# A change to a kernel

A Trainium2 kernel in Tile. Each change is traced through the code before it is run; then its result is given, and at the end why.

## The inputs

From the reference program:

~~~python
D_MODEL = 1024
BATCH = 1
SEQ = 128
DEPTH = 2
DEC_BATCH = 1
DEC_SEQ = 256
PAST_LEN = 128
GRID_W = 64
N_MIXERS = 2
N_ATTN_LAYERS = (DEPTH + 1) // 2
N_GMLP_LAYERS = DEPTH // 2
N_HEADS = 16
HEAD_DIM = D_MODEL // N_HEADS
NA_ROWS = 8
NA_COLS = 16
Q_BLOCK = 128
CHUNK = 128
GMLP_WIDTH = 2 * D_MODEL
GMLP_GROUPS = 16
GMLP_GROUP_DIM = GMLP_WIDTH // GMLP_GROUPS
FFN_DIM = 2816
CONV_W = 3
EPS = 1e-6
kernel_name = 'hybrid_natten_gmlp_diffusion_step'
_drawn_inputs = setup_inputs
def setup_inputs(seed: int = 0) -> dict:
    key = jax.random.key(seed)
    ks = jax.random.split(key, 24)
    D, E, F, G = D_MODEL, GMLP_WIDTH, FFN_DIM, GMLP_GROUPS
    nrm = jax.random.normal
    return {
        'x_prompt': nrm(ks[0], (BATCH, SEQ, D), jnp.float32),
        'x_sample': nrm(ks[1], (DEC_BATCH, DEC_SEQ, D), jnp.float32),
        'cache_k': nrm(ks[2], (DEC_BATCH, N_ATTN_LAYERS, N_HEADS, PAST_LEN, HEAD_DIM), jnp.float32),
        'cache_v': nrm(ks[3], (DEC_BATCH, N_ATTN_LAYERS, N_HEADS, PAST_LEN, HEAD_DIM), jnp.float32),
        'c': nrm(ks[4], (DEC_BATCH, D), jnp.float32),
        'c_ctx': nrm(ks[5], (D,), jnp.float32),
        'w_ada': nrm(ks[6], (DEPTH, D, 6 * D), jnp.float32) * D ** -0.5,
        'b_ada': nrm(ks[7], (DEPTH, 6 * D), jnp.float32) * 0.01,
        'norm_mix_g': 1.0 + 0.02 * nrm(ks[8], (DEPTH, D), jnp.float32),
        'norm_ffn_g': 1.0 + 0.02 * nrm(ks[9], (DEPTH, D), jnp.float32),
        'norm_final_g': 1.0 + 0.02 * nrm(ks[10], (D,), jnp.float32),
        'w_qkv': nrm(ks[11], (N_ATTN_LAYERS, D, 3 * D), jnp.float32) * D ** -0.5,
        'w_attn_out': nrm(ks[12], (N_ATTN_LAYERS, D, D), jnp.float32) * D ** -0.5,
        'rpb': 0.2 * nrm(ks[13], (N_ATTN_LAYERS, N_HEADS, 2 * NA_ROWS - 1, 2 * NA_COLS - 1), jnp.float32),
        'w_gmlp_in': nrm(ks[14], (N_GMLP_LAYERS, D, 2 * E), jnp.float32) * D ** -0.5,
        'g_gmlp_v': 1.0 + 0.02 * nrm(ks[15], (N_GMLP_LAYERS, E), jnp.float32),
        'w_spatial': nrm(ks[16], (N_GMLP_LAYERS, G, CHUNK, CHUNK), jnp.float32) * CHUNK ** -0.5,
        'b_spatial': 1.0 + 0.01 * nrm(ks[17], (N_GMLP_LAYERS, G, CHUNK), jnp.float32),
        'w_gmlp_out': nrm(ks[18], (N_GMLP_LAYERS, E, D), jnp.float32) * E ** -0.5,
        'w_ffn_up': nrm(ks[19], (DEPTH, D, 2 * F), jnp.float32) * D ** -0.5,
        'w_ffn_conv': nrm(ks[20], (DEPTH, CONV_W, 2 * F), jnp.float32) * CONV_W ** -0.5,
        'b_ffn_conv': 0.01 * nrm(ks[21], (DEPTH, 2 * F), jnp.float32),
        'w_ffn_down': nrm(ks[22], (DEPTH, F, D), jnp.float32) * F ** -0.5,
    }
def setup_inputs(seed=0):
    import zlib
    import numpy as np
    out = dict(_drawn_inputs(seed))
    spreads = {}
    factors = {'norm_mix_g': 3.261,
     'norm_ffn_g': 2.982,
     'norm_final_g': 24.02,
     'rpb': 22.872,
     'g_gmlp_v': 186.898,
     'b_spatial': 200.0,
     'b_ffn_conv': 7.213,
     'cache_k': 8.0,
     'cache_v': 8.0}
    for name, (base, spread) in spreads.items():
        noise = np.random.default_rng([zlib.crc32(name.encode()), seed]).standard_normal(out[name].shape)
        drawn = base * np.exp(spread * noise) if base else spread * noise
        out[name] = __import__('jax').numpy.asarray(drawn.astype(out[name].dtype))
    for name, factor in factors.items():
        out[name] = (out[name] * factor).astype(out[name].dtype)
    return out
~~~

## The kernel

This version passes the check below. Parts that the changes do not touch are left out, as marked.

~~~python
from contextlib import ExitStack
import concourse.bass as bass
import concourse.tile as tile
from concourse import mybir
from concourse.masks import make_identity
from concourse._compat import with_exitstack
F32 = mybir.dt.float32
F32R = mybir.dt.float32r
BF16 = mybir.dt.bfloat16
AF = mybir.ActivationFunctionType
ALU = mybir.AluOpType
AX = mybir.AxisListType
P = 128
D = 1024
KD = D // P
NPR = 128
NSA = 256
NT = NPR + NSA
GROUPS = ((0, 0, NPR), (1, NPR, NT))
HD = 64
NPAIR = 8
E2 = 2048
NG = 16
FF = 2816
KF = FF // P
EPS = 1e-6
FAR = 1e30
SM, CM, GM, SF, CF, GF = range(6)
O_MIXG, O_FFNG, O_FIN, O_GV, O_CW, O_CB = 0, 16, 32, 40, 56, 320
NPRM = 408
ADA_BUFS = 4
@with_exitstack
def backbone(ctx: ExitStack, tc: tile.TileContext, xT_in, cond_in, condr_in, b_ada_in, prm_in,
             ckT_in, cv_in, wsT_in, bs_in, rpb_in, w_ada, w_ada0, w_adaT, w_qk, w_v, w_o, w_gu, w_gv,
             w_gout, w_up, w_down, y_out, skT_out, sv_out):
    nc = tc.nc
    PSUM = bass.MemoryType.PSUM
    cst = ctx.enter_context(tc.tile_pool(name="cst", bufs=1))
    stg = ctx.enter_context(tc.tile_pool(name="stg", bufs=3))
    whp = ctx.enter_context(tc.tile_pool(name="whp", bufs=5))
    wlp = ctx.enter_context(tc.tile_pool(name="wlp", bufs=5))
    adp = ctx.enter_context(tc.tile_pool(name="adp", bufs=ADA_BUFS))
    hp = ctx.enter_context(tc.tile_pool(name="hp", bufs=1))
    tmp = ctx.enter_context(tc.tile_pool(name="tmp", bufs=1))
    ps_mm = ctx.enter_context(tc.tile_pool(name="ps_mm", bufs=3, space=PSUM))
    ps_sc = ctx.enter_context(tc.tile_pool(name="ps_sc", bufs=2, space=PSUM))
    ps_ta = ctx.enter_context(tc.tile_pool(name="ps_ta", bufs=1, space=PSUM))
    ps_tb = ctx.enter_context(tc.tile_pool(name="ps_tb", bufs=1, space=PSUM))
    ps_ad = ctx.enter_context(tc.tile_pool(name="ps_ad", bufs=1, space=PSUM))
    def bank(pool):
        return pool.tile([P, 512], F32, name="bank", tag="bank")
    written = tc.manual_schedule(engines={mybir.EngineType.PE, mybir.EngineType.Activation,
                                          mybir.EngineType.DVE, mybir.EngineType.SP})
    written.__enter__()
    x = [cst.tile([P, NT], F32, name=f"x{k}") for k in range(KD)]
    for k in range(KD):
        (nc.sync, nc.scalar)[k % 2].dma_start(x[k], xT_in[:, k, :])
    cond = cst.tile([P, KD, 2], F32, name="cond")
    nc.gpsimd.dma_start(cond, cond_in)
    b_ada = cst.tile([P, 2, 48], F32, name="b_ada")
    nc.gpsimd.dma_start(b_ada, b_ada_in)
    prm = cst.tile([P, NPRM], F32, name="prm")
    nc.gpsimd.dma_start(prm, prm_in)
    zero = cst.tile([P, 1], F32, name="zero")
    nc.vector.memset(zero, 0.0)
    nc.scalar.activation(zero, zero, AF.Silu)
    fill = cst.tile([P, 512], BF16, name="fill")
    nc.vector.memset(fill, 1.0)
    cond_s = cst.tile([P, KD, 32], F32, name="cond_s")
    nc.vector.memset(cond_s, 0.0)
    ident = cst.tile([P, P], F32, name="ident")
    make_identity(nc, ident)
    ones = cst.tile([P, P], F32, name="ones")
    nc.vector.memset(ones, 1.0)
    mhalf = cst.tile([P, 4], F32, name="mhalf")
    nc.vector.memset(mhalf, -0.5)
    def col(o):
        return prm[:, o:o + 1]
    def load(src, ahead=0):
        a, b = src.shape[1], src.shape[2]
        n = a * b
        st = stg.tile([P, 1024], F32, name="st", tag="st")
        hi = whp.tile([P, 1024], F32R, name="hi", tag="hi")
        nc.sync.dma_start(st[:, :n].rearrange("p (a b) -> p a b", b=b), src)
        lo = wlp.tile([P, 1024], F32R, name="lo", tag="lo")
        with tc.high_priority(ahead):
            nc.scalar.copy(hi[:, :n], st[:, :n])
            nc.vector.tensor_tensor(lo[:, :n], st[:, :n], hi[:, :n].bitcast(F32), ALU.subtract)
        return (hi[:, :n].rearrange("p (a b) -> p a b", b=b),
                lo[:, :n].rearrange("p (a b) -> p a b", b=b))
    def mac(out, a, b, start, stop):
        nc.tensor.matmul(out, a[0], b[0], start=start, stop=False)
        nc.tensor.matmul(out, a[0], b[1], start=False, stop=False)
        nc.tensor.matmul(out, a[1], b[0], start=False, stop=stop)
    def split(hi, lo, src):
        nc.scalar.copy(hi, src)
        nc.vector.tensor_tensor(lo, src, hi.bitcast(F32), ALU.subtract)
    mods = [cst.tile([P, 6, KD, 2], F32, name=f"mod{l}") for l in range(2)]
    def gain(l, pc, ks):
        g = (O_MIXG if pc == CM else O_FFNG) + 8 * l
        n = ks.stop - ks.start
        nc.vector.scalar_tensor_tensor(
            mods[l][:, pc, ks], mods[l][:, pc, ks], 1.0,
            prm[:, g + ks.start:g + ks.stop].unsqueeze(2).to_broadcast([P, n, 2]),
            ALU.add, ALU.mult)
    def ada_load(f):
        w = []
        for hf in range(2):
            st = adp.tile([P, D], F32, name="adw", tag="adw")
            w.append(st.rearrange("p (a b) -> p a b", b=256))
            nc.sync.dma_start(w[hf], w_ada0[f, hf])
        return w
    def ada_products(w):
        pa = bank(ps_ad)
        for kk in range(4):
            for hf in range(2):
                for q in range(2):
                    j = 2 * hf + q
                    nc.tensor.matmul(pa[32 * j:32 * j + 32, 0:P], cond_s[:, 4 * hf + kk, :],
                                     w[hf][:, kk, P * q:P * q + P], start=(kk == 0),
                                     stop=(kk == 3), tile_position=(0, 32 * j))
        sb = tmp.tile([P, 256], F32, name="ada_sb", tag="ada_sb")
        nc.scalar.copy(sb[:, :P], pa[:, :P])
        return sb
    def ada_turned(f, sb, tpool):
        tp = bank(tpool)
        nc.tensor.transpose(tp[:, :P], sb[:, :P], ident)
        t = tp[:, :P].rearrange("p (h q r) -> p h q r", h=2, r=32)
        m = mods[0][:, 0:2, f]
        nc.vector.tensor_tensor(m, t[:, 0, :, 0:2],
                                b_ada[:, 0, 0:16].rearrange("p (q k) -> p q k", q=2)[:, :, f]
                                .unsqueeze(2).to_broadcast([P, 2, 2]), ALU.add)
        nc.vector.tensor_tensor(m, m, t[:, 1, :, 0:2], ALU.add)
        gain(0, CM, slice(f, f + 1))
    class Ada:
        def __init__(self):
            order = [(0, GM), (0, SF), (0, CF)]
            self.todo = [(l, pc, k) for l, pc in order for k in range(KD)]
            self.ready = []
            self.pa = self.done = None
        def load(self, n):
            for _ in range(n):
                if len(self.ready) == ADA_BUFS or not self.todo:
                    return
                l, pc, k = self.todo.pop(0)
                t = adp.tile([P, D], F32, name="adw", tag="adw")
                nc.sync.dma_start(t, w_ada[k * P:(k + 1) * P, (pc - GM) * D:(pc - GM + 1) * D])
                self.ready.append((l, pc, k, t))
        def run(self, n):
            for _ in range(n):
                if not self.ready:
                    self.load(1)
                self.one(*self.ready.pop(0))
        def one(self, l, pc, k, t):
            self.flush()
            if k == 0:
                self.pa = bank(ps_ad)
            for j in range(4):
                nc.tensor.matmul(self.pa[32 * j:32 * j + 32, 0:256], cond_s[:, k, :],
                                 t[:, 256 * j:256 * j + 256], start=(k == 0),
                                 stop=(k == KD - 1), tile_position=(0, 32 * j))
            if k == KD - 1:
                sb = tmp.tile([P, 256], F32, name="ada_sb", tag="ada_sb")
                nc.scalar.copy(sb, self.pa[:, 0:256])
                self.done = (l, pc, sb)
# ... lines 166 to 182 left out
    class AdaV:
        def __init__(self):
            self.cs = self.junk = None
            def both(l, p, q):
                return [(l, pc, k) for k in range(KD) for pc in (p, q)]
            def one(l, p):
                return [(l, p, k) for k in range(KD)]
            self.todo = (both(1, SM, CM)[:8]
                         + [t for k in range(KD) for t in ((0, GF, k), both(1, SM, CM)[8 + k])]
                         + one(1, GM) + both(1, SF, CF) + one(1, GF))
        def start(self, pool):
            self.cs = [pool.tile([P, D], F32, name=f"cs{c}") for c in range(2)]
            self.junk = pool.tile([P, D], BF16, name="junk")
            for c in range(2):
                nc.sync.dma_start(self.cs[c], condr_in[c:c + 1, :].partition_broadcast(P))
                nc.scalar.activation(self.cs[c], self.cs[c], AF.Silu)
        def run(self, n):
            for _ in range(n):
                l, pc, k = self.todo.pop(0)
                t = adp.tile([P, D], F32, name="adw", tag="adw")
                nc.sync.dma_start(t, w_adaT[l, pc, k])
                m = mods[l][:, pc, k]
                for c in range(2):
                    tc.keep_in_program_order(nc.vector.tensor_tensor_reduce(
                        self.junk, t, self.cs[c], 1.0, 0.0, ALU.mult, ALU.add, m[:, c:c + 1]))
                nc.vector.tensor_scalar(m, m, b_ada[:, l, pc * 8 + k:pc * 8 + k + 1], None, ALU.add)
                if pc in (CM, CF):
                    gain(l, pc, slice(k, k + 1))
    ada_v = AdaV()
    def mod(l, pc, k, c):
        return mods[l][:, pc, k, c:c + 1]
    sq = {}
    def square(k, tag="t384"):
        if k == 0:
            sq["acc"] = tmp.tile([P, NT], F32, name="sqacc", tag="sqacc")
            nc.scalar.activation(sq["acc"], x[k], AF.Square)
            return
        t = tmp.tile([P, NT], F32, name="t384", tag=tag, bufs=2 if tag == "t384" else 1)
        nc.scalar.activation(t, x[k], AF.Square)
        if k < KD - 1:
            nc.vector.tensor_tensor(sq["acc"], sq["acc"], t, ALU.add)
        else:
            sq["last"] = t
    def sums(pin=False, between=None):
        ss = bank(ps_tb)
        for i, src in enumerate((sq["acc"], sq["last"])):
            if i and between is not None:
                between()
            for b in range(3):
                mm = nc.tensor.matmul(ss[:, 2 * b:2 * b + 2], src[:, b * P:(b + 1) * P], ones[:, 0:2],
                                 start=(i == 0 and b == 0), stop=(i == 1 and b == 2))
                if pin:
                    tc.keep_in_program_order(mm)
        return ss
    def inverse(ss):
        v = tmp.tile([P, 4], F32, name="rv", tag="rv", bufs=2)
        return rsqrt(ss[:, 0:6].rearrange("p (b c) -> p b c", c=2)[:, :, 0], v[:, 0:3], 1.0 / D)
    def rms():
        return spread(inverse(sums()))
    def spread(r):
        R = bank(ps_tb)
        for b in range(3):
            mm = nc.tensor.matmul(R[:, b * P:(b + 1) * P], r[:, b:b + 1].to_broadcast([P, P]), ident,
                                  start=True, stop=True)
        return R
    def rsqrt(src, v, scale):
        n = v.shape[1]
        nc.vector.tensor_scalar(v, src, scale, EPS, ALU.mult, ALU.add)
        y = tmp.tile([P, 4], F32, name="ry", tag="ry", bufs=2)[:, :n]
        nc.gpsimd.tensor_tensor(y, v, mhalf[:, :n], ALU.pow)
        t = tmp.tile([P, 4], F32, name="rt", tag="rt", bufs=2)[:, :n]
        nc.vector.tensor_tensor(t, y, y, ALU.mult)
        nc.vector.scalar_tensor_tensor(t, t, -0.5, v, ALU.mult, ALU.mult)
        r = tmp.tile([P, 4], F32, name="rr", tag="rr", bufs=2)[:, :n]
        nc.vector.scalar_tensor_tensor(r, t, 1.5, y, ALU.add, ALU.mult)
        return r
    hhi = hp.tile([P, KD, NT + 2], F32R, name="hhi")
    hlo = hp.tile([P, KD, NT + 2], F32R, name="hlo")
    def modulated(l, shift, scale, k, R):
        u = tmp.tile([P, NT], F32, name="t384", tag="t384", bufs=2)
        for c, a, b in GROUPS:
            nc.vector.scalar_tensor_tensor(u[:, a:b], x[k][:, a:b], mod(l, scale, k, c),
                                           R[:, a:b], ALU.mult, ALU.mult)
            nc.scalar.activation(hhi[:, k, a:b], u[:, a:b], AF.Identity,
                                 bias=mod(l, shift, k, c))
            nc.vector.scalar_tensor_tensor(hlo[:, k, a:b], u[:, a:b], mod(l, shift, k, c),
                                           hhi[:, k, a:b].bitcast(F32),
                                           ALU.add, ALU.subtract)
    def early(nxt, k):
        l, shift, scale = nxt
        split(hhi[:, k, NT:], hlo[:, k, NT:], mods[l][:, shift, k])
        for c, a, b in GROUPS:
            g = mod(l, scale, k, c)
            nc.scalar.activation(hhi[:, k, a:b], x[k][:, a:b], AF.Copy, scale=g)
            nc.vector.scalar_tensor_tensor(hlo[:, k, a:b], x[k][:, a:b], g,
                                           hhi[:, k, a:b].bitcast(F32), ALU.mult, ALU.subtract)
    def norm_first(nxt, units):
        w = [load(u) for u in units]
        Rp = rms()
        R = tmp.tile([P, NT], F32, name="R0", tag="R0")
        nc.scalar.copy(R, Rp[:, :NT])
        ps = [bank(q) for q in (ps_mm, ps_mm, ps_sc, ps_ta)[:len(w)]]
        for k in range(KD):
            for wi, p in zip(w, ps):
                mac(p[:, :NT + 2], wsel(wi, k, slice(0, P)), h(k, slice(0, NT + 2)),
                    k == 0, k == KD - 1)
        for k in range(KD):
            modulated(*nxt, k, R)
        return ps, R
    def late(ps, R, wkp):
        t = wkp.tile([P, NT], F32, name="lt", tag="lt")
        c = wkp.tile([P, 2], F32, name="lc", tag="lc")
        nc.vector.tensor_tensor(t, ps[:, :NT], R, ALU.mult)
        nc.vector.tensor_copy(c, ps[:, NT:NT + 2])
        return t, c
    def h(k, s=slice(0, NT)):
        return hhi[:, k, s], hlo[:, k, s]
    def residual(l, gate, m, ps, nxt=None):
        for c, a, b in GROUPS:
            nc.vector.scalar_tensor_tensor(x[m][:, a:b], ps[:, a:b], mod(l, gate, m, c),
                                           x[m][:, a:b], ALU.mult, ALU.add)
        square(m)
        if nxt is not None:
            early(nxt, m)
        if l == 1 and gate == GF:
            nc.scalar.activation(x[m], x[m], AF.Copy, scale=col(O_FIN + m))
    def wsel(w, k, s):
        return w[0][:, k, s], w[1][:, k, s]
    def attention(pool, wkp):
        mask = pool.tile([P, 64], F32, name="mask")
        nc.gpsimd.memset(mask, 0.0)
        for rr in range(2):
            mk = mask[64 * rr:64 * rr + 64]
            nc.gpsimd.affine_select(out=mk[:, 0:48], in_=mk[:, 0:48], pattern=[[1, 48]],
                                    compare_op=ALU.is_ge, fill=FAR, base=8,
                                    channel_multiplier=-1)
            nc.gpsimd.affine_select(out=mk[:, 16:64], in_=mk[:, 16:64], pattern=[[-1, 48]],
                                    compare_op=ALU.is_ge, fill=FAR, base=7 - 16,
                                    channel_multiplier=1)
        V = pool.tile([P, 3, D], F32, name="V")
        cv = pool.tile([P, D], F32, name="cv")
        ohi = [pool.tile([P, NT], F32R, name=f"ohi{t}") for t in range(NPAIR)]
        olo = [pool.tile([P, NT], F32R, name=f"olo{t}") for t in range(NPAIR)]
        acc = [bank(q) for q in (ps_mm, ps_mm, ps_mm, ps_sc, ps_sc, ps_ta)]
        def busy(n):
            for _ in range(n):
                nc.tensor.matmul(acc[4], fill[:, 0:P], fill, start=True, stop=True)
        def v_load(late):
            st = stg.tile([P, 1024], F32, name="st", tag="st")
            if late:
                nc.vector.memset(st[:, 0:1], 0.0)
            return st
        def v_start(k, st):
            nc.sync.dma_start(st, w_v[k])
        def v_split(st, halves=1):
            hi = whp.tile([P, 1024], F32R, name="hi", tag="hi")
            lo = wlp.tile([P, 1024], F32R, name="lo", tag="lo")
            nc.scalar.copy(hi, st)
            return st, hi, lo
        def v_low(w, a, b):
            st, hi, lo = w
            nc.vector.tensor_tensor(lo[:, a:b], st[:, a:b], hi[:, a:b].bitcast(F32), ALU.subtract)
        def shaped(k, R, between=None):
            u = tmp.tile([P, NT], F32, name="t384", tag="t384", bufs=2)
            for c, a, b in GROUPS:
                nc.vector.scalar_tensor_tensor(u[:, a:b], x[k][:, a:b], mod(0, CM, k, c),
                                               R[:, a:b], ALU.mult, ALU.mult)
                nc.scalar.activation(hhi[:, k, a:b], u[:, a:b], AF.Identity, bias=mod(0, SM, k, c))
            if between is not None:
                between()
            for c, a, b in GROUPS:
                nc.vector.scalar_tensor_tensor(hlo[:, k, a:b], u[:, a:b], mod(0, SM, k, c),
                                               hhi[:, k, a:b].bitcast(F32), ALU.add, ALU.subtract)
        aw = {0: ada_load(0)}
        busy(8)
        ss = bank(ps_tb)
        for k in range(KD):
            t = tmp.tile([P, NT], F32, name="t384", tag=("t384", "t384", "R0")[k % 3],
                         bufs=1 if k % 3 == 2 else 2)
            if k % 2:
                nc.vector.tensor_tensor(t, x[k], x[k], ALU.mult)
            else:
                nc.scalar.activation(t, x[k], AF.Square)
            if k == 4:
                nc.scalar.activation(cond_s[:, :, 0:2], cond, AF.Silu)
            for b in range(3):
                nc.tensor.matmul(ss[:, 2 * b:2 * b + 2], t[:, b * P:(b + 1) * P], ones[:, 0:2],
                                 start=(k == 0 and b == 0), stop=(k == KD - 1 and b == 2))
            if k < 6:
                busy(1)
        st = [v_load(True)]
        v_start(0, st[0])
        aw[1] = ada_load(1)
        r = inverse(ss)
        st.append(v_load(True))
        v_start(1, st[1])
        busy(2)
        sb = ada_products(aw.pop(0))
        aw[2] = ada_load(2)
        st.append(v_load(False))
        v_start(2, st[2])
        busy(2)
        ada_turned(0, sb, ps_ta)
        Rp = spread(r)
        w = v_split(st.pop(0))
        R = tmp.tile([P, NT], F32, name="R0", tag="R0")
        shaped(0, Rp, lambda: v_low(w, 0, 512))
        nc.scalar.copy(R, Rp[:, :NT])
        busy(8)
        v_low(w, 512, 1024)
        def v_part(k, w, parts):
            hl = [p.rearrange("p (a b) -> p a b", b=D) for p in w[1:]]
            for half, b in parts:
                mac(acc[3 * half + b], h(k, slice(b * P, (b + 1) * P)),
                    (hl[0][:, 0, 512 * half:512 * half + 512], hl[1][:, 0, 512 * half:512 * half + 512]),
                    k == 0, k == KD - 1)
        def v_out(half):
            for b in range(3):
                (nc.scalar.copy if b != 1 else nc.vector.tensor_copy)(
                    V[:, b, 512 * half:512 * half + 512], acc[3 * half + b])
        parts = [(half, b) for half in range(2) for b in range(3)]
        for k in range(KD - 1):
            v_part(k, w, parts[:1])
            sb = ada_products(aw.pop(k + 1))
            if k + 3 < KD:
                aw[k + 3] = ada_load(k + 3)
                st.append(v_load(False))
                v_start(k + 3, st[-1])
            v_part(k, w, parts[1:2])
            ada_turned(k + 1, sb, ps_tb)
            w2 = v_split(st.pop(0))
            shaped(k + 1, R)
            v_low(w2, 0, 1024)
            v_part(k, w, parts[2:])
            w = w2
        allm = slice(0, P)
        HS = (slice(0, HD), slice(HD, P))
        KPARTS = ((V[:, 1], 0), (cv, 256), (V[:, 2], 512))
        def weights():
            for t in range(NPAIR):
                yield w_qk[1, t]
                yield w_qk[0, t]
            yield from (w_o[m] for m in range(KD))
        coming = weights()
        staged, units = [], []
        def fetch():
            src = next(coming, None)
            if src is None:
                return
            st = stg.tile([P, 1024], F32, name="st", tag="st")
            nc.sync.dma_start(st.rearrange("p (a b) -> p a b", b=P), src)
            staged.append(st)
        def ready():
            st = staged.pop(0)
            hi = whp.tile([P, 1024], F32R, name="hi", tag="hi")
            lo = wlp.tile([P, 1024], F32R, name="lo", tag="lo")
            split(hi, lo, st)
            fetch()
            units.append(tuple(p.rearrange("p (a b) -> p a b", b=P) for p in (hi, lo)))
        def products():
            w, p = units.pop(0), bank(ps_mm)
            for k in range(KD):
                mac(p[:, :NT], wsel(w, k, allm), h(k), k == 0, k == KD - 1)
            return p
        def cache(t):
            kT = wkp.tile([P, 512], F32, name="kT", tag="kT", bufs=1)
            nc.sync.dma_start(kT[:, 256:384], ckT_in[:, t, :])
            return kT
        def keys(t, kT, p):
            nc.scalar.copy(kT[:, 0:256], p[:, 0:256])
            nc.scalar.copy(kT[:, 384:512], p[:, 256:384])
            nc.gpsimd.dma_start(skT_out[:, t, :], kT[:, 0:NPR])
            k = [wkp.tile([P, 512], F32R, name=n, tag=n) for n in ("khi", "klo")]
            split(*k, kT)
            return k
        def queries(p):
            q = [wkp.tile([P, NT], F32R, name=n, tag=n) for n in ("qhi", "qlo")]
            s = -HD ** -0.5
            nc.scalar.activation(q[0], p[:, :NT], AF.Copy, scale=s)
            nc.vector.scalar_tensor_tensor(q[1], p[:, :NT], s, q[0].bitcast(F32), ALU.mult, ALU.subtract)
            return q
        bt = pool.tile([P, 2, 5, P], F32, name="bt")
        nc.gpsimd.memset(bt[:, :, 1], 0.0)
        nc.gpsimd.memset(bt[:, :, 3], 0.0)
        def bias_load(t):
            btr = wkp.tile([P, 2, 219], F32, name="btr", tag="btr", bufs=1)
            for rr in range(2):
                nc.sync.dma_start(
                    btr[64 * rr:64 * rr + 64],
                    bass.AP(rpb_in.tensor, rpb_in.offset + 2 * t * 465 + (5 - rr) * 31 - 48,
                            [[1, 64], [465, 2], [1, 219]]))
            return btr
        def bias(btr):
            for hh in range(2):
                v = btr[:, hh]
                slots = bass.AP(v.tensor, v.offset, [v.ap[0], (62, 3), (31, 2), (1, 64)])
                nc.vector.tensor_tensor(
                    bt[:, hh, 0::2].rearrange("p g (j c) -> p g j c", j=2),
                    mask.unsqueeze(1).unsqueeze(1).to_broadcast([P, 3, 2, 64]),
                    slots[:, :, :, ::-1], ALU.subtract)
        def scores(b, q, k, sc):
            for cols, qs, ks in ((slice(0, NT), NPR + b * P, slice(NPR, 512)),
                                 (slice(NT, 512), 0, slice(0, NPR)))[:2 - b]:
                for i, (qp, kp) in enumerate(((0, 0), (0, 1), (1, 0))):
                    for hh in range(2):
                        nc.tensor.matmul(sc[hh][:, cols], q[qp][HS[hh], qs:qs + P], k[kp][HS[hh], ks],
                                         start=i == 0, stop=i == 2)
        def exps(b, sc, pr, pc):
            st = wkp.tile([P, 3, 4], F32, name="st", tag="st", bufs=4)
# ... lines 492 to 505 left out
        def normalized(st, ps):
            nc.vector.reciprocal(st[:, 2, :len(ps)], st[:, 1, :len(ps)])
            for i, p in enumerate(ps):
                nc.vector.tensor_scalar(p, p, st[:, 2, i:i + 1], None, ALU.mult)
        def turn(pr, pc):
            ta, tb = bank(ps_ta), bank(ps_tb)
            for g in range(3):
                for b in range(2):
                    o = g * 256 + b * P
                    nc.tensor.transpose((ta[:, o:o + P] if g < 2 else tb[:, o - 512:o - 512 + P]),
                                        pr[:, b, g * P:g * P + P], ident)
            nc.tensor.transpose(tb[:, 256:384], pc, ident)
            return ta, tb
        def turned(hh, two):
            pT = wkp.tile([P, 896], F32, name="pT", tag=f"pT{hh}", bufs=1)
            nc.scalar.copy(pT[:, 0:512], two[0])
            nc.scalar.copy(pT[:, 512:896], two[1][:, :384])
            return pT
        def values(t, pT, pool=ps_mm):
            pv = bank(pool)
            def part(hh, cols, vv, o, n, start, stop):
                nc.tensor.matmul(pv[64 * hh:64 * hh + 64, cols], vv[:, P * t + 64 * hh:P * t + 64 * hh + 64],
                                 pT[hh][:, o:o + n], start=start, stop=stop, tile_position=(0, 64 * hh))
            for i, (vv, o) in enumerate(KPARTS):
                for hh in range(2):
                    part(hh, slice(NPR, NT), vv, o, 256, i == 0, i == 2)
            for hh in range(2):
                part(hh, slice(0, NPR), V[:, 0], 768, 128, True, True)
            split(ohi[t], olo[t], pv[:, :NT])
        for _ in range(3):
# ... lines 536 to 547 left out
        K = keys(0, kT, p)
# ... lines 549 to 551 left out
        Q = queries(p)
        old = None
        for t in range(NPAIR):
            last = t == NPAIR - 1
            pr = [wkp.tile([P, 2, NT], F32, name="pr", tag="pr", bufs=4) for _ in range(2)]
            pc = [wkp.tile([P, NPR], F32, name="pc", tag="pc", bufs=4) for _ in range(2)]
# ... lines 558 to 574 left out
            else:
                K = keys(t + 1, kT, p)
# ... lines 577 to 580 left out
            if not last:
# ... lines 582 to 584 left out
                Q = queries(p)
# ... lines 586 to 590 left out
        out = {}
        def output(m, ks, pool=None):
            if m not in out:
                out[m] = (units.pop(0), bank(pool))
            for k in ks:
                mac(out[m][1][:, :NT], wsel(out[m][0], k, allm), (ohi[k], olo[k]), k == 0, k == KD - 1)
# ... lines 597 to 621 left out
    def conv(l, i, ps, wkp, tag):
        t = wkp.tile([P, NT], F32, name=tag, tag=tag)
        cw = [col(O_CW + (l * 3 + j) * 44 + i) for j in range(3)]
        nc.scalar.activation(t, ps[:, :NT], AF.Identity, bias=col(O_CB + l * 44 + i), scale=cw[1])
        for _, a, b in GROUPS:
            nc.vector.scalar_tensor_tensor(t[:, a + 1:b], ps[:, a:b - 1], cw[0], t[:, a + 1:b],
                                           ALU.mult, ALU.add)
            nc.vector.scalar_tensor_tensor(t[:, a:b - 1], ps[:, a + 1:b], cw[2], t[:, a:b - 1],
                                           ALU.mult, ALU.add)
        return t
    def ffn(l, pool, wkp, fill):
        ahi = [pool.tile([P, NT], F32R, name=f"ahi{i}") for i in range(KF)]
        alo = [pool.tile([P, NT], F32R, name=f"alo{i}") for i in range(KF)]
        allm = slice(0, P)
        def gate(i, pg, pv):
            g = conv(l, i, pg, wkp, "cg")
            v = conv(l, KF + i, pv, wkp, "cv")
            nc.scalar.activation(g, g, AF.Silu)
            nc.vector.tensor_tensor(g, g, v, ALU.mult)
            nc.scalar.copy(ahi[i], g)
            nc.vector.tensor_tensor(alo[i], g, ahi[i].bitcast(F32), ALU.subtract)
        order = [j for i in range(KF) for j in (i, KF + i)]
        ps, R = norm_first((l, SF, CF), [w_up[l, j] for j in order[:4]])
        def joined(p):
            t, c = late(p, R, wkp)
            for i, a, b in GROUPS:
                nc.scalar.activation(t[:, a:b], t[:, a:b], AF.Identity, bias=c[:, i:i + 1])
            return t
# ... lines 650 to 670 left out
    def gmlp(pool, wkp):
        vn = [pool.tile([P, 3, 512], F32, name="vn", tag="q", bufs=5) for _ in range(4)]
        bst = pool.tile([P, 3, 4, 6], F32, name="bst")
        mv = pool.tile([P, 3, 2], F32, name="mv")
        mhi = [pool.tile([P, NT], F32R, name=f"mhi{g}") for g in range(NG)]
        mlo = []
        ps, R = norm_first((1, SM, CM), [w_gu[g] for g in range(4)])
        us = []
        for g in range(4):
            t, c = late(ps[g], R, wkp)
            u = pool.tile([P, NT], F32, name=f"u{g}")
# ... lines 682 to 684 left out
        for q in range(4):
            acc = [bank(ps_mm) for _ in range(3)]
            for s in range(4):
                w = load(w_gv[q, s])
                for kk in range(2):
                    k = 2 * s + kk
                    for b in range(3):
                        mac(acc[b], h(k, slice(b * P, (b + 1) * P)), wsel(w, kk, slice(0, 512)),
                            k == 0, k == KD - 1)
            ada_v.run(3)
            for b in range(3):
                d = vn[q][:, b, :]
                nc.scalar.activation(d, acc[b], AF.Gelu_apprx_tanh)
                nc.vector.bn_stats(bst[:, b, q, :], d)
        for b in range(3):
            nc.vector.bn_aggr(mv[:, b, :], bst[:, b])
        rstd = rsqrt(mv[:, :, 1], tmp.tile([P, 4], F32, name="rv", tag="rv", bufs=2)[:, 0:3], 1.0)
        for q in range(4):
            for b in range(3):
                d = vn[q][:, b, :]
                nc.vector.tensor_scalar(d, d, mv[:, b, 0:1], rstd[:, b:b + 1],
                                        ALU.subtract, ALU.mult)
        allm = slice(0, P)
        for g in range(NG):
            if g % 2 == 0:
                ws = wkp.tile([P, 2, P], F32, name="ws", tag="ws")
                nc.sync.dma_start(ws, wsT_in[:, g:g + 2, :])
                bs = wkp.tile([P, 2, P], F32, name="bs", tag="bs")
                nc.sync.dma_start(bs, bs_in[g:g + 2, :].partition_broadcast(P))
            if g < 4:
                u = us[g]
            else:
                w = load(w_gu[g])
                pu = bank(ps_mm)
                for k in range(KD):
                    mac(pu[:, :NT], wsel(w, k, allm), h(k), k == 0, k == KD - 1)
                u = wkp.tile([P, NT], F32, name="u", tag="u", bufs=1)
                nc.scalar.activation(u, pu[:, :NT], AF.Gelu_apprx_tanh)
            pm = bank(ps_sc)
            for b in range(3):
                nc.tensor.matmul(pm[:, b * P:b * P + P], vn[g // 4][:, b, (g % 4) * P:(g % 4) * P + P],
                                 ws[:, g % 2, :], start=True, stop=True)
            m = wkp.tile([P, 3, P], F32, name="m", tag="m")
            nc.vector.scalar_tensor_tensor(
                m, pm[:, :NT].rearrange("p (b c) -> p b c", c=P), col(O_GV + g),
                bs[:, g % 2, :].unsqueeze(1).to_broadcast([P, 3, P]), ALU.mult, ALU.add)
            m2 = m.rearrange("p b c -> p (b c)")
            nc.vector.tensor_tensor(m2, m2, u, ALU.mult)
            if g % 4 == 0:
                lo4 = pool.tile([P, 4, NT], F32R, name="mlo", tag="q", bufs=5)
            mlo.append(lo4[:, g % 4, :])
            split(mhi[g], mlo[g], m2)
            if g > 3 and g % 2:
                ada_v.run(1)
        for m in range(KD):
            if m < 6:
                ada_v.run(1)
            ps = bank(ps_mm if m % 2 else ps_sc)
            for k0 in (0, 8):
                w = load(w_gout[m, :, k0:k0 + 8, :])
                for kk in range(KD):
                    k = k0 + kk
                    mac(ps[:, :NT], wsel(w, kk, allm), (mhi[k], mlo[k]), k == 0, k == NG - 1)
            residual(1, GM, m, ps, (1, SF, CF))
    with tc.tile_pool(name="att", bufs=1) as pool, tc.tile_pool(name="attw", bufs=2) as wkp:
        attention(pool, wkp)
    csp = ctx.enter_context(tc.tile_pool(name="cs", bufs=1))
    ada_v.start(csp)
    with tc.tile_pool(name="ffn0", bufs=1) as pool, tc.tile_pool(name="ffn0w", bufs=2) as wkp:
        ffn(0, pool, wkp, True)
    with tc.tile_pool(name="gm", bufs=1) as pool, tc.tile_pool(name="gmw", bufs=2) as wkp:
        gmlp(pool, wkp)
    with tc.tile_pool(name="ffn1", bufs=1) as pool, tc.tile_pool(name="ffn1w", bufs=2) as wkp:
        ffn(1, pool, wkp, False)
    with tc.tile_pool(name="fin", bufs=1) as pool:
        turned = [[bank(q) for q in two] for two in ((ps_ta, ps_ad), (ps_sc, ps_sc), (ps_mm, ps_mm))]
        def turn(ks):
            for k in ks:
                for b in range(3):
                    o = (k % 4) * P
                    tc.keep_in_program_order(nc.tensor.transpose(
                        turned[b][k // 4][:, o:o + P], x[k][:, b * P:(b + 1) * P], ident))
        r = inverse(sums(True, lambda: turn(range(3))))
        turn(range(3, KD))
        for b in range(3):
            for half in range(2):
                y = pool.tile([P, 512], F32, name=f"y{b}{half}")
                if half:
                    nc.scalar.activation(y, turned[b][half], AF.Copy, scale=r[:, b:b + 1])
                else:
                    nc.vector.tensor_scalar(y, turned[b][half], r[:, b:b + 1], None, ALU.mult)
                (nc.sync, nc.scalar)[half].dma_start(y_out[b, :, 512 * half:512 * half + 512], y)
def _layout(inp):
    import numpy as np
    A = {n: np.asarray(a) for n, a in inp.items()}
    def feat(a):
        a = a.reshape(a.shape[:-1] + (a.shape[-1] // P, P))
        return np.moveaxis(a, -1, 0)
    xx = np.concatenate([A["x_prompt"][0], A["x_sample"][0]], axis=0)
    xT = xx.T.reshape(KD, P, NT).transpose(1, 0, 2)
    cond = feat(np.stack([A["c_ctx"], A["c"][0]])).transpose(0, 2, 1)
    prm = np.concatenate([
        feat(A["norm_mix_g"]).reshape(P, -1), feat(A["norm_ffn_g"]).reshape(P, -1),
        feat(A["norm_final_g"]), feat(A["g_gmlp_v"][0]),
        feat(A["w_ffn_conv"]).reshape(P, -1), feat(A["b_ffn_conv"]).reshape(P, -1)], axis=1)
    ckT = A["cache_k"][0, 0].reshape(NPAIR, 2, P, HD).transpose(1, 3, 0, 2).reshape(P, NPAIR, P)
    cv = A["cache_v"][0, 0].transpose(1, 0, 2).reshape(P, D)
    wsT = A["w_spatial"][0].transpose(2, 0, 1)
    def units(w):
        k, m = w.shape
        return w.reshape(k // P, P, m // P, P).transpose(2, 1, 0, 3)
    w_qkv, w_gin, w_ada = A["w_qkv"][0], A["w_gmlp_in"][0], A["w_ada"]
    w_ada0 = w_ada[0, :, :2 * D].reshape(2, 4, P, 2, KD, P).transpose(4, 0, 2, 1, 3, 5)
    w_adaT = w_ada.reshape(2, D, 6, KD, P).transpose(0, 2, 3, 4, 1)
    return {
        "xT": xT, "cond": cond, "condr": np.stack([A["c_ctx"], A["c"][0]]),
        "b_ada": feat(A["b_ada"]), "prm": prm, "ckT": ckT, "cv": cv,
        "wsT": wsT, "bs": A["b_spatial"][0], "rpb": A["rpb"][0, :, :, ::-1], "w_ada": w_ada[0, :, 2 * D:5 * D],
        "w_ada0": w_ada0.reshape(KD, 2, P, 4, 256), "w_adaT": w_adaT,
        "w_qk": units(w_qkv[:, :2 * D]).reshape(2, NPAIR, P, KD, P),
        "w_v": w_qkv[:, 2 * D:].reshape(KD, P, 2, 512),
        "w_o": units(A["w_attn_out"][0]),
        "w_gu": units(w_gin[:, :E2]),
        "w_gv": w_gin[:, E2:].reshape(4, 2, P, 4, 512).transpose(3, 0, 2, 1, 4),
        "w_gout": units(A["w_gmlp_out"][0]),
        "w_up": np.stack([units(w) for w in A["w_ffn_up"]]),
        "w_down": np.stack([units(w) for w in A["w_ffn_down"]]),
    }
_OUTS = (("y", (3, P, D)), ("skT", (P, NPAIR, NPR)), ("sv", (P, D)))
def kernel(**inputs):
    import numpy as np
    import concourse.bacc as bacc
    from concourse.bass_utils import run_bass_kernel_spmd
    nc = bacc.Bacc("TRN2", target_bir_lowering=False, num_devices=1)
    arrays, args = {}, []
    for name, a in _layout(inputs).items():
        a = np.ascontiguousarray(a)
        arrays[f"in_{name}"] = a
        args.append(nc.dram_tensor(f"in_{name}", a.shape, mybir.dt.from_np(a.dtype),
                                   kind="ExternalInput").ap())
    for name, shape in _OUTS:
        args.append(nc.dram_tensor(f"out_{name}", shape, F32, kind="ExternalOutput").ap())
# ... lines 827 to 835 left out
~~~

## The check

Each version is built for the chip and then run in the instruction-level simulator with its race detector on. The run must end, and the outputs must be finite and agree with the reference within bounds. A version can fail by a data race, a semaphore race, a deadlock, NaN or inf, wrong values, a read of memory that it has not written, or a refusal by the build. The simulator fills memory that was never written with NaN and refuses most reads of bytes that still belong to an earlier tile. Tile gives a tile its slot at its first write; tiles of one tag take their slots in the order in which the code first writes them, while other ready work may be reordered; a deadlock over slots is found when the kernel is built. The race detector takes semaphore waits and drains, with what follows from them, as order. Queue order serves between TensorE's matmuls and transposes, except in the row-tile case below; on another engine it does not order a compute instruction's write after an earlier compute instruction's read, whatever the distance. It also counts as data races, when nothing orders them, two engines on one PSUM bank and 32-partition quadrant, reads included; two matmuls from different row tiles of one tiling mode into one bank and quadrant; and two Pool instructions in which different Q7 cores both read or both write the same 16 partitions, the cores being counted from each operand's start partition. A wait on an engine's compute instruction covers its earlier compute instructions. Most reads of SBUF or PSUM bytes last written under another tensor's name are refused, padding included.

## Change 1, to the kernel above

~~~diff
--- before.py
+++ after.py
@@ -30,7 +30,7 @@
 NPRM = 408
 ADA_BUFS = 4
 @with_exitstack
-def backbone(ctx: ExitStack, tc: tile.TileContext, xT_in, cond_in, condr_in, b_ada_in, prm_in,
+def backbone(ctx: ExitStack, tc: tile.TileContext, x_in, cond_in, condr_in, b_ada_in, prm_in,
              ckT_in, cv_in, wsT_in, bs_in, rpb_in, w_ada, w_ada0, w_adaT, w_qk, w_v, w_o, w_gu, w_gv,
              w_gout, w_up, w_down, y_out, skT_out, sv_out):
     nc = tc.nc
@@ -52,9 +52,10 @@
     written = tc.manual_schedule(engines={mybir.EngineType.PE, mybir.EngineType.Activation,
                                           mybir.EngineType.DVE, mybir.EngineType.SP})
     written.__enter__()
+    xs = [wlp.tile([P, D], F32R, name="lo", tag="lo").bitcast(F32) for _ in range(3)]
+    for b in range(3):
+        (nc.sync, nc.scalar)[b % 2].dma_start(xs[b], x_in[b])
     x = [cst.tile([P, NT], F32, name=f"x{k}") for k in range(KD)]
-    for k in range(KD):
-        (nc.sync, nc.scalar)[k % 2].dma_start(x[k], xT_in[:, k, :])
     cond = cst.tile([P, KD, 2], F32, name="cond")
     nc.gpsimd.dma_start(cond, cond_in)
     b_ada = cst.tile([P, 2, 48], F32, name="b_ada")
@@ -103,10 +104,12 @@
             mods[l][:, pc, ks], mods[l][:, pc, ks], 1.0,
             prm[:, g + ks.start:g + ks.stop].unsqueeze(2).to_broadcast([P, n, 2]),
             ALU.add, ALU.mult)
-    def ada_load(f):
+    def ada_load(f, late=False):
         w = []
         for hf in range(2):
             st = adp.tile([P, D], F32, name="adw", tag="adw")
+            if late:
+                nc.vector.memset(st[:, 0:1], 0.0)
             w.append(st.rearrange("p (a b) -> p a b", b=256))
             nc.sync.dma_start(w[hf], w_ada0[f, hf])
         return w
@@ -122,8 +125,7 @@
         sb = tmp.tile([P, 256], F32, name="ada_sb", tag="ada_sb")
         nc.scalar.copy(sb[:, :P], pa[:, :P])
         return sb
-    def ada_turned(f, sb, tpool):
-        tp = bank(tpool)
+    def ada_turned(f, sb, tp):
         nc.tensor.transpose(tp[:, :P], sb[:, :P], ident)
         t = tp[:, :P].rearrange("p (h q r) -> p h q r", h=2, r=32)
         m = mods[0][:, 0:2, f]
@@ -212,25 +214,27 @@
     def mod(l, pc, k, c):
         return mods[l][:, pc, k, c:c + 1]
     sq = {}
-    def square(k, tag="t384"):
+    def square(k, tag="t384", apart=True):
+        sq["last"] = None
         if k == 0:
             sq["acc"] = tmp.tile([P, NT], F32, name="sqacc", tag="sqacc")
             nc.scalar.activation(sq["acc"], x[k], AF.Square)
             return
         t = tmp.tile([P, NT], F32, name="t384", tag=tag, bufs=2 if tag == "t384" else 1)
         nc.scalar.activation(t, x[k], AF.Square)
-        if k < KD - 1:
+        if k < KD - 1 or not apart:
             nc.vector.tensor_tensor(sq["acc"], sq["acc"], t, ALU.add)
         else:
             sq["last"] = t
     def sums(pin=False, between=None):
         ss = bank(ps_tb)
-        for i, src in enumerate((sq["acc"], sq["last"])):
+        srcs = [src for src in (sq["acc"], sq["last"]) if src is not None]
+        for i, src in enumerate(srcs):
             if i and between is not None:
                 between()
             for b in range(3):
                 mm = nc.tensor.matmul(ss[:, 2 * b:2 * b + 2], src[:, b * P:(b + 1) * P], ones[:, 0:2],
-                                 start=(i == 0 and b == 0), stop=(i == 1 and b == 2))
+                                 start=(i == 0 and b == 0), stop=(i == len(srcs) - 1 and b == 2))
                 if pin:
                     tc.keep_in_program_order(mm)
         return ss
@@ -301,7 +305,7 @@
         for c, a, b in GROUPS:
             nc.vector.scalar_tensor_tensor(x[m][:, a:b], ps[:, a:b], mod(l, gate, m, c),
                                            x[m][:, a:b], ALU.mult, ALU.add)
-        square(m)
+        square(m, apart=nxt is None)
         if nxt is not None:
             early(nxt, m)
         if l == 1 and gate == GF:
@@ -324,22 +328,20 @@
         ohi = [pool.tile([P, NT], F32R, name=f"ohi{t}") for t in range(NPAIR)]
         olo = [pool.tile([P, NT], F32R, name=f"olo{t}") for t in range(NPAIR)]
         acc = [bank(q) for q in (ps_mm, ps_mm, ps_mm, ps_sc, ps_sc, ps_ta)]
+        idle = bank(ps_ad)
         def busy(n):
             for _ in range(n):
-                nc.tensor.matmul(acc[4], fill[:, 0:P], fill, start=True, stop=True)
-        def v_load(late):
+                nc.tensor.matmul(idle, fill[:, 0:P], fill, start=True, stop=True)
+        def v_load(k):
             st = stg.tile([P, 1024], F32, name="st", tag="st")
-            if late:
-                nc.vector.memset(st[:, 0:1], 0.0)
+            nc.sync.dma_start(st, w_v[k])
             return st
-        def v_start(k, st):
-            nc.sync.dma_start(st, w_v[k])
-        def v_split(st, halves=1):
+        def v_high(st):
             hi = whp.tile([P, 1024], F32R, name="hi", tag="hi")
             lo = wlp.tile([P, 1024], F32R, name="lo", tag="lo")
             nc.scalar.copy(hi, st)
             return st, hi, lo
-        def v_low(w, a, b):
+        def v_low(w, a=0, b=1024):
             st, hi, lo = w
             nc.vector.tensor_tensor(lo[:, a:b], st[:, a:b], hi[:, a:b].bitcast(F32), ALU.subtract)
         def shaped(k, R, between=None):
@@ -353,43 +355,47 @@
             for c, a, b in GROUPS:
                 nc.vector.scalar_tensor_tensor(hlo[:, k, a:b], u[:, a:b], mod(0, SM, k, c),
                                                hhi[:, k, a:b].bitcast(F32), ALU.add, ALU.subtract)
+        def turn_x(k, o, bs):
+            for b in bs:
+                nc.tensor.transpose(o[:, b * P:b * P + P], xs[b][:, k * P:k * P + P], ident)
+        def copy_x(k, o):
+            (nc.scalar.copy if k % 2 else nc.vector.tensor_copy)(x[k], o[:, :NT])
         aw = {0: ada_load(0)}
+        st = [v_load(0)]
         busy(8)
-        ss = bank(ps_tb)
-        for k in range(KD):
-            t = tmp.tile([P, NT], F32, name="t384", tag=("t384", "t384", "R0")[k % 3],
-                         bufs=1 if k % 3 == 2 else 2)
-            if k % 2:
-                nc.vector.tensor_tensor(t, x[k], x[k], ALU.mult)
+        ssq = tmp.tile([P, 4], F32, name="ssq", tag="ssq")
+        junk = whp.tile([P, D], F32R, name="hi", tag="hi").bitcast(F32)
+        for b in range(3):
+            if b == 1:
+                jv = whp.tile([P, D], F32R, name="hi", tag="hi").bitcast(F32)
+                nc.vector.tensor_tensor_reduce(jv, xs[b], xs[b], 1.0, 0.0, ALU.mult, ALU.add, ssq[:, b:b + 1])
             else:
-                nc.scalar.activation(t, x[k], AF.Square)
-            if k == 4:
-                nc.scalar.activation(cond_s[:, :, 0:2], cond, AF.Silu)
-            for b in range(3):
-                nc.tensor.matmul(ss[:, 2 * b:2 * b + 2], t[:, b * P:(b + 1) * P], ones[:, 0:2],
-                                 start=(k == 0 and b == 0), stop=(k == KD - 1 and b == 2))
-            if k < 6:
-                busy(1)
-        st = [v_load(True)]
-        v_start(0, st[0])
-        aw[1] = ada_load(1)
-        r = inverse(ss)
-        st.append(v_load(True))
-        v_start(1, st[1])
-        busy(2)
+                nc.scalar.activation(junk, xs[b], AF.Square, accum_out=ssq[:, b:b + 1])
+            for k in range(6):
+                turn_x(k, acc[k], (b,))
+            busy(1)
+        nc.scalar.activation(cond_s[:, :, 0:2], cond, AF.Silu)
+        aw[1] = ada_load(1, True)
+        st.append(v_load(1))
+        r = rsqrt(ssq[:, 0:3], tmp.tile([P, 4], F32, name="rv", tag="rv", bufs=2)[:, 0:3], 1.0 / D)
+        for k in range(6):
+            copy_x(k, acc[k])
+        busy(4)
+        Rp = spread(r)
         sb = ada_products(aw.pop(0))
         aw[2] = ada_load(2)
-        st.append(v_load(False))
-        v_start(2, st[2])
-        busy(2)
-        ada_turned(0, sb, ps_ta)
-        Rp = spread(r)
-        w = v_split(st.pop(0))
+        st.append(v_load(2))
+        for k in (6, 7):
+            turn_x(k, acc[k - 2], range(3))
+        w = v_high(st.pop(0))
+        ada_turned(0, sb, acc[5][:, NT:512])
+        shaped(0, Rp, lambda: v_low(w, 0, 512))
         R = tmp.tile([P, NT], F32, name="R0", tag="R0")
-        shaped(0, Rp, lambda: v_low(w, 0, 512))
         nc.scalar.copy(R, Rp[:, :NT])
-        busy(8)
+        for k in (6, 7):
+            copy_x(k, acc[k - 2])
         v_low(w, 512, 1024)
+        busy(5)
         def v_part(k, w, parts):
             hl = [p.rearrange("p (a b) -> p a b", b=D) for p in w[1:]]
             for half, b in parts:
@@ -402,17 +408,19 @@
                     V[:, b, 512 * half:512 * half + 512], acc[3 * half + b])
         parts = [(half, b) for half in range(2) for b in range(3)]
         for k in range(KD - 1):
+            if k:
+                w2 = v_high(st.pop(0))
+                v_low(w2)
             v_part(k, w, parts[:1])
             sb = ada_products(aw.pop(k + 1))
             if k + 3 < KD:
                 aw[k + 3] = ada_load(k + 3)
-                st.append(v_load(False))
-                v_start(k + 3, st[-1])
+                st.append(v_load(k + 3))
             v_part(k, w, parts[1:2])
-            ada_turned(k + 1, sb, ps_tb)
-            w2 = v_split(st.pop(0))
-            shaped(k + 1, R)
-            v_low(w2, 0, 1024)
+            ada_turned(k + 1, sb, bank(ps_tb))
+            if not k:
+                w2 = v_high(st.pop(0))
+            shaped(k + 1, R, None if k else lambda: v_low(w2))
             v_part(k, w, parts[2:])
             w = w2
         allm = slice(0, P)
@@ -705,21 +713,22 @@
                 nc.vector.tensor_scalar(d, d, mv[:, b, 0:1], rstd[:, b:b + 1],
                                         ALU.subtract, ALU.mult)
         allm = slice(0, P)
+        def u_part(g):
+            w = load(w_gu[g])
+            pu = bank(ps_mm)
+            for k in range(KD):
+                mac(pu[:, :NT], wsel(w, k, allm), h(k), k == 0, k == KD - 1)
+            u = wkp.tile([P, NT], F32, name="u", tag="u", bufs=2)
+            nc.scalar.activation(u, pu[:, :NT], AF.Gelu_apprx_tanh)
+            us.append(u)
+        u_part(4)
         for g in range(NG):
             if g % 2 == 0:
                 ws = wkp.tile([P, 2, P], F32, name="ws", tag="ws")
                 nc.sync.dma_start(ws, wsT_in[:, g:g + 2, :])
                 bs = wkp.tile([P, 2, P], F32, name="bs", tag="bs")
                 nc.sync.dma_start(bs, bs_in[g:g + 2, :].partition_broadcast(P))
-            if g < 4:
-                u = us[g]
-            else:
-                w = load(w_gu[g])
-                pu = bank(ps_mm)
-                for k in range(KD):
-                    mac(pu[:, :NT], wsel(w, k, allm), h(k), k == 0, k == KD - 1)
-                u = wkp.tile([P, NT], F32, name="u", tag="u", bufs=1)
-                nc.scalar.activation(u, pu[:, :NT], AF.Gelu_apprx_tanh)
+            u = us[g]
             pm = bank(ps_sc)
             for b in range(3):
                 nc.tensor.matmul(pm[:, b * P:b * P + P], vn[g // 4][:, b, (g % 4) * P:(g % 4) * P + P],
@@ -734,6 +743,8 @@
                 lo4 = pool.tile([P, 4, NT], F32R, name="mlo", tag="q", bufs=5)
             mlo.append(lo4[:, g % 4, :])
             split(mhi[g], mlo[g], m2)
+            if 4 < g + 1 < NG:
+                u_part(g + 1)
             if g > 3 and g % 2:
                 ada_v.run(1)
         for m in range(KD):
@@ -781,7 +792,6 @@
         a = a.reshape(a.shape[:-1] + (a.shape[-1] // P, P))
         return np.moveaxis(a, -1, 0)
     xx = np.concatenate([A["x_prompt"][0], A["x_sample"][0]], axis=0)
-    xT = xx.T.reshape(KD, P, NT).transpose(1, 0, 2)
     cond = feat(np.stack([A["c_ctx"], A["c"][0]])).transpose(0, 2, 1)
     prm = np.concatenate([
         feat(A["norm_mix_g"]).reshape(P, -1), feat(A["norm_ffn_g"]).reshape(P, -1),
@@ -797,7 +807,7 @@
     w_ada0 = w_ada[0, :, :2 * D].reshape(2, 4, P, 2, KD, P).transpose(4, 0, 2, 1, 3, 5)
     w_adaT = w_ada.reshape(2, D, 6, KD, P).transpose(0, 2, 3, 4, 1)
     return {
-        "xT": xT, "cond": cond, "condr": np.stack([A["c_ctx"], A["c"][0]]),
+        "x": xx.reshape(3, P, D), "cond": cond, "condr": np.stack([A["c_ctx"], A["c"][0]]),
         "b_ada": feat(A["b_ada"]), "prm": prm, "ckT": ckT, "cv": cv,
         "wsT": wsT, "bs": A["b_spatial"][0], "rpb": A["rpb"][0, :, :, ::-1], "w_ada": w_ada[0, :, 2 * D:5 * D],
         "w_ada0": w_ada0.reshape(KD, 2, P, 4, 256), "w_adaT": w_adaT,
~~~

### Trace

**Step 1. Hunks in order.**
- Signature: `xT_in` becomes `x_in`; DRAM shape (3,128,1024).
- Start: three `xs` tiles from `wlp` tag "lo" (bufs=5), loaded by DMA; the `x[k]` loads go.
- `ada_load`: optional `memset` of one column, tag "adw" (bufs=4).
- `ada_turned`: takes the PSUM target instead of a pool.
- `square`/`sums`/`residual`: the last square may be folded into `sq["acc"]`.
- `attention` helpers: `idle = bank(ps_ad)` replaces `acc[4]` in `busy`; `v_load`, `v_high`, `v_low` reshaped.
- `attention` prologue: squares with accumulator into `ssq`, `turn_x` transposes into `acc[0..5]`, `copy_x` into `x[k]`, `busy` calls moved.
- Loop over k: `v_high`/`v_low` earlier for k>0; `bank(ps_tb)` passed in.
- `gmlp`: `u_part(g)` one group ahead, tag "u" bufs=2.
- `_layout`: "xT" replaced by "x" at the same position.

**Step 2. Layout.** `xx.reshape(3, P, D)` puts token b*128+p in row p of block b. `turn_x` transposes `xs[b][:, k*P:k*P+P]` to feature-by-token at columns b*128 of `o`. That matches the old `xT[:, k, :]`. The dict keeps its order, so positional arguments still line up. The tail of `kernel` is left out. Values agree.

**Step 3. `xs` slots.** `xs` takes 3 of the 5 "lo" slots, first written by the DMAs on SP, ACT, SP. Later "lo" tiles: w0 takes slot 4, w1 slot 5, w2 (k=1) needs an `xs` slot. The last readers of `xs` are the squares and `turn_x` for k=6,7, all written before the k loop. No cycle there. The bytes are written and read through the same tile by bitcast, as `split` does with `hi.bitcast(F32)`.

**Step 4. "hi" slots.** `junk` 1, `jv` 2, w0 3, w1 4, w2 5, w3 back to the slot of `junk` or `jv`. The last access of `junk` is the square for b=2. `junk` is first written at b=0, `jv` at b=1, in code order. Closed.

**Step 5. `ssq`.** Columns 0 and 2 come from ACT accumulators, column 1 from the DVE reduce. `rsqrt(ssq[:, 0:3], ...)` reads only those three, after Tile's dependencies. Scale 1/D and the EPS match the former sum. Column 3 is never read.

**Step 6. PSUM census.** `acc` holds 3 ps_mm + 2 ps_sc + 1 ps_ta banks; `spread` and the loop's `ada_turned` use ps_tb; `idle` and `pa` both use ps_ad. The total is 8 banks. ps_ad has `bufs=1`, and every `bank()` uses tag "bank", so `idle` and each `pa` share one slot. Does every access of `idle` precede the first `pa`?

**Step 7. The uses of ps_ad in PE order.** The written order on PE is:
- `busy(8)`: first write of `idle`; it gets the only ps_ad slot.
- three rounds of 18 transposes in all, each round with `busy(1)`: writes `idle`.
- `busy(4)`: writes `idle`.
- `Rp = spread(r)`: ps_tb.
- `sb = ada_products(aw.pop(0))`: `pa = bank(ps_ad)`, whose first matmul needs a ps_ad slot.
- `turn_x` for k=6,7, then the `ada_turned(0, ...)` transpose.
- `busy(5)`: writes `idle` again, through `nc.tensor.matmul(idle, fill[:, 0:P], fill, start=True, stop=True)`.

A tile's release depends on all its accessors, the five matmuls of `busy(5)` included. So `pa` cannot have its slot until `busy(5)` has run.

**Step 8. Could `busy(5)` be scheduled before `pa`?** Its operands are ready, so a free scheduler could hoist it. But `written = tc.manual_schedule(engines={mybir.EngineType.PE, ...})` is entered before this code, and no printed line leaves it before the prologue ends. The PE queue is thus kept in the written order: `pa`'s first matmul comes ahead of `busy(5)`. That matmul waits for the release of `idle`, and the release waits for matmuls behind it on the same queue. This is a cycle. The omitted lines 166 to 182 lie between `Ada.one` and `AdaV`; nothing printed suggests they end the schedule, and the explicit order of the prologue relies on it.

**Step 9. Did the earlier code have the same cycle?** There `busy` wrote `acc[4]`, a ps_sc bank held alone through the V products, so `busy(8)` after `ada_products` cost no slot. `ada_products` was the only ps_ad user in this stretch, and each `pa` was read by `nc.scalar.copy(sb[:, :P], pa[:, :P])` before the next. The cycle is new.

**Step 10. `acc` reuse.** `acc[4]` and `acc[5]` take x[4] and x[5], are copied, and `acc[4]`, `acc[5]` then take x[6] and x[7] (`acc[k - 2]`). `ada_turned(0, sb, acc[5][:, NT:512])` uses columns 384 to 511, disjoint from the x columns 0 to 383. The DVE reads of that strip precede `v_part`, whose `start` matmul overwrites the bank. PSUM bits: the Trainium skill says a `start` matmul clears bits over the bank but not data, and nothing accumulates there at the time. Data is intact.

**Step 11. "adw" and "st".** aw0 and aw1 fill 4 "adw" slots. aw2's load follows `ada_products(aw.pop(0))` in the code and needs only aw0's release. Three `st` tiles fill "st"; `v_load(3)` at k=0 needs v0, last read by `v_low(w, 512, 1024)` before the loop. At k=1 `v_load(4)` needs v1, read by `v_high` and `v_low` in k=0. At k=4 `v_load(7)` needs v4, split at the start of that trip. No cycle of their own.

**Step 12. Loop operands.** At k=0, `w2` is bound before `shaped(1, R, lambda: v_low(w2))`. For k>0 it is bound at the top of the trip. The last trip, k=6, pops v7, and no further tile is needed.

**Step 13. Squares.** With `nxt` given, `apart` is False: all eight squares enter `acc` and `sq["last"]` is None, so `sums` issues three matmuls with stop at i=0, b=2. In the final use `nxt` is None, so both sources exist and `between` runs. The callers inside the omitted part of ffn are not visible.

**Step 14. `gmlp`.** `u_part(4)` appends index 4 if the omitted lines append u0 to u3. At g=4 `u_part(5)` takes the second "u" slot, at g=5 `u_part(6)` takes u4's, whose reader at g=4 is already written. At g=14 `u_part(15)` is last. No cycle. Growth is one [P,384] F32 tile, 1.5 KiB; the pool total cannot be formed from the printed lines.

**Step 15. Weighing.** The other changes close. The ps_ad cycle needs no race and no timing: it depends only on one slot, the pinned PE order, and `busy(5)` behind `ada_products(aw.pop(0))`. It is met while the build schedules, before any value is computed. The forecast is a deadlock over the slot of ps_ad; the remaining doubt is how strictly the manual schedule pins PE.

Verdict before the run: it deadlocks (chance of passing: 6 in 100).

### Result

The version deadlocked.

~~~text
DeadlockException: Deadlock detected!
Tile adw_270 (needed by I-271, InstDMACopy from kernel.py::114) is waiting for a slot of tag 'adw' (without tag= or offset=, a tile's tag is its name) of pool 'adp' (bufs=4); all of that tag's slots are held by adw_178, adw_180, adw_220, adw_223.
Tile bank_251 (needed by I-252, InstMatmult from kernel.py::122) is waiting for a slot of tag 'bank' (without tag= or offset=, a tile's tag is its name) of pool 'ps_ad' (bufs=1); all of that tag's slots are held by bank_177.
If the tiles on a line above must be live at the same time, raise bufs= for their tag or give some of them another tag.
  line 837, in kernel: with tile.TileContext(nc) as tc:
~~~

## Trying a fix

Steps 7 and 8 found this fault: `bank_251` is `pa`, waiting for the one `ps_ad` slot that `bank_177`, `idle`, holds until `busy(5)`. The `adw_270` line follows from it: `ada_load(2)` needs a buffer of `ada_load(0)`, whose readers are the blocked products. `busy(5)` needs a tile of its own.

~~~diff
--- before.py
+++ after.py
@@ -396,4 +396,5 @@
             copy_x(k, acc[k - 2])
         v_low(w, 512, 1024)
+        idle = bank(ps_ad)
         busy(5)
         def v_part(k, w, parts):
~~~

The first `idle` now ends at `busy(4)`, so `pa` can take the slot. The new `idle` is first written after `pa` and needs only its copy to `sb`; the next `pa` follows `busy(5)` on the same queue. `busy` reads the rebound name. No bank is added. The remaining risk is a second fault that the deadlock hid: the left-out lines or the strip in `acc[5]`. Chance of passing: 83 in 100.

The patched version passed the check.

The pass confirms that a second `ps_ad` tile removes the deadlock and that the check finds no further fault behind it; the patched version was not run on a chip. The patch cures the fault. It gives up no overlap: the transpose in `ada_turned(0, ...)`, ahead of `busy(5)` on PE, already waits for the copy of `pa` to `sb`. Having `busy(5)` write `acc[3]`, whose x columns `copy_x` has read by then, would be another place to mend.

## Why change 1 failed

The deciding rule is that a tile holds its slot until its last access. An access left behind another tile's first write, on a queue kept in written order, closes a cycle when the pool has one slot. Before the change `busy` wrote `acc[4]`, a `ps_sc` bank that `attention` held already.

On a chip. The build stops while the instructions are being ordered, so no program exists and nothing reaches a chip.

The trace in hindsight. The forecast of a deadlock was right. Steps 7 and 8 decided it, and the message settles the doubt in steps 8 and 15 about how strictly the schedule pins PE.

Step 11 is false on "At k=4 `v_load(7)` needs v4, split at the start of that trip": v0 is popped in the prologue and v1 at k=0, so v4 is split at the start of trip 3, and trip 4 splits v5. Its conclusion of no cycle over "st" stands, as the pass of the patched version bears out. Steps 2, 8, 13 and 14 touched left-out lines, and said so or hedged.

To carry over. When a tile with several uses shares a tag with other tiles, list every later access of it. Check that none stands, on an engine held in written order, after the first write of the tile that must take its slot, and that none waits for that write in another way. With bufs=1 that is the next tile of the tag.
